# A change to a kernel

A Trainium2 kernel in raw Bass. Each change is traced through the code before it is run; then its result is given, and at the end why.

## The inputs

From the reference program:

~~~python
D_MODEL = 2048
BATCH = 1
SEQ = 256
DEPTH = 1
D_RNN = 2048
RNN_BLOCKS = 16
RNN_BLOCK_W = D_RNN // RNN_BLOCKS
CONV_W = 4
LRU_C = 8.0
HEAD_DIM = 128
HEADS_PER_GROUP = 8
DILATED_GROUPS = ((128, 1), (512, 4), (2048, 16))
N_GROUPS = len(DILATED_GROUPS)
N_ATTN_HEADS = N_GROUPS * HEADS_PER_GROUP
D_QKV = N_ATTN_HEADS * HEAD_DIM
D_ATTN_OUT = HEADS_PER_GROUP * HEAD_DIM
ATTN_BLOCK = 128
ROPE_THETA = 500000.0
ROT_DIM = HEAD_DIM // 4
NORM_EPS = 1e-6
SPLIT_SIZES = (D_RNN, D_RNN, D_QKV, D_QKV, D_QKV, D_ATTN_OUT, D_MODEL, D_MODEL)
D_IN_TOTAL = 2 * D_RNN + 3 * D_QKV + D_ATTN_OUT + 2 * D_MODEL
DEPTH_2 = 2
CTX_LEN = 256
GRID_W = 64
D_MIX = D_MODEL
ATT_WIDTH = D_MIX // 2
POOL_WIDTH = D_MIX // 4
CONV_WIDTH = D_MIX - ATT_WIDTH - POOL_WIDTH
ATT_HEADS = 8
ATT_HD = ATT_WIDTH // (2 * ATT_HEADS)
ATT_VD = 2 * ATT_HD
POOL_WINDOWS = (2, 4, 8, 16)
POOL_GROUPS = len(POOL_WINDOWS)
POOL_GD = POOL_WIDTH // POOL_GROUPS
CONV_K = 31
Q_BLOCK = 128
EPS = 1e-6
def setup_inputs(seed=0):
    out = dict(first_inputs(seed))
    for name, value in second_inputs(seed + 1).items():
        if name != "x":
            out[name + "_2"] = value
    return out
def setup_inputs(seed=0):
    import zlib
    import numpy as np
    out = dict(_drawn_inputs(seed))
    spreads = {}
    factors = {'b_rg': 8.0,
     'b_ig': 8.0,
     'ln_post_g': 3.881,
     'b_mod_2': 4.352,
     'norm_g_2': 5.092,
     'lambda_q1_2': 6.335,
     'lambda_k1_2': 6.06,
     'lambda_q2_2': 7.448,
     'lambda_k2_2': 64.0,
     'subln_g_2': 23.649,
     'pool_scale_2': 8.0,
     'b_dw_2': 34.087,
     'conv_ln_g_2': 32.185,
     'conv_ln_b_2': 64.0}
    for name, (base, spread) in spreads.items():
        noise = np.random.default_rng([zlib.crc32(name.encode()), seed]).standard_normal(out[name].shape)
        drawn = base * np.exp(spread * noise) if base else spread * noise
        out[name] = jnp.asarray(drawn.astype(out[name].dtype))
    for name, factor in factors.items():
        out[name] = (out[name] * factor).astype(out[name].dtype)
    return out
~~~

## The kernel

This version passes the check below. Parts that the changes do not touch are left out, as marked.

~~~python
from contextlib import ExitStack
import math
import concourse.bass as bass
from concourse import mybir
F32 = mybir.dt.float32
F32R = mybir.dt.float32r
ALU = mybir.AluOpType
ACT = mybir.ActivationFunctionType
AX = mybir.AxisListType
ds = bass.ds
P = 128
T = 256
NT = T // P
D = 2048
KT = D // P
CH = 512
EPS = 1e-6
D_RNN = 2048
HG = 8
# ... lines 20 to 24 left out
AG_COL = V_COL + D_QKV
GR_COL = AG_COL + HG * P
GA_COL = GR_COL + D
TAPS1 = 4
SCALE1 = float(P) ** -0.5
LK, SK = 4, 2
NLOAD, NSPLIT = 4, 4
IT1 = 4
# ... lines 33 to 40 stand in the diff
HP = H2 // 2
POOL_W = D // 4
GD = POOL_W // 4
TAPS2 = 31
HALO = TAPS2 // 2
PADW = 16
# ... lines 47 to 54 left out
        self.sem, self.base, self.n = sem, 0, 0
    def link(self, ins):
        ins.then_inc(self.sem, 1)
        self.n += 1
        return self.base + self.n
    def wait(self, eng, value=None):
# ... lines 61 to 63 left out
        self.per = per
# ... lines 65 to 68 left out
def build_program(nc, t, out):
    with ExitStack() as ctx:
        KB = 1024
        base = nc.sbuf_base + (-nc.sbuf_base) % 64
        def at(name, off, shape, dt=F32):
            return nc.alloc_sbuf_tensor_at(name, shape, dt, offset=base + off)
        def sem(name):
            return ctx.enter_context(nc.semaphore(name))
        raw = at("raw", 0, [P, NLOAD, LK, CH])
        w_hi = at("w_hi", 32 * KB, [P, NSPLIT, SK, CH], F32R)
        w_lo = at("w_lo", 48 * KB, [P, NSPLIT, SK, CH], F32R)
# ... lines 80 to 82 left out
        cols_b = at("cols_b", c0 + 1024, [P, P])
# ... lines 84 to 90 left out
        h_hi = at("h_hi", regH, [P, KT, T], F32R)
        h_lo = at("h_lo", regH + 16 * KB, [P, KT, T], F32R)
        u_hi = at("u_hi", regU, [P, KT, T], F32R)
        u_lo = at("u_lo", regU + 16 * KB, [P, KT, T], F32R)
        o_hi = at("o_hi", regO, [P, HG, T], F32R)
        o_lo = at("o_lo", regO + 8 * KB, [P, HG, T], F32R)
        rt = 152 * KB
# ... lines 98 to 110 left out
        sg = at("sg", o3, [P, 4, T])
# ... lines 112 to 119 left out
        m_hi = at("m_hi", rt, [P, KT, T], F32R)
        m_lo = at("m_lo", rt + 16 * KB, [P, KT, T], F32R)
        sig = at("sig", rt + 32 * KB, [P, NT, CH])
        mm = at("mm", rt + 36 * KB, [P, NT, CH])
        mt = at("mt", rt + 40 * KB, [P, NT, CH])
# ... lines 125 to 127 left out
        y_tc = at("y_tc", regU, [P, NT, D])
        x_res = at("x_res", regU + 16 * KB, [P, NT, D])
        g_bc = at("g_bc", regO, [P, D])
        rows_a = at("rows_a", rt + 24 * KB, [P, P])
        rows_b = at("rows_b", rt + 24 * KB + 512, [P, P])
# ... lines 133 to 150 stand in the diff
        stg = at("stg", rt, [P, NT, CH])
        stg2 = at("stg2", rt + 4 * KB, [P, NT, CH])
# ... lines 153 to 178 left out
        gbc = at("gbc", rt + 8 * KB, [P, D])
        ytmp = at("ytmp", rt, [P, NT, CH])
# ... lines 181 to 187 stand in the diff
        LAM, NRM, CV, CCV, BDW, PSC = 0, 16, 48, 64, 80, 88
        raw_ready = [sem(f"raw_ready{i}") for i in range(NLOAD)]
        hi_ready, lo_ready, split_used = (sem(n) for n in ("hi_ready", "lo_ready", "split_used"))
        const_in, x_in, rows_in = sem("const_in"), sem("x_in"), sem("rows_in")
        colsT, cols_ready, sp_ready, spn_ready = sem("colsT"), sem("cols_ready"), sem("sp_ready"), sem("spn_ready")
# ... lines 193 to 196 left out
        roped, qkT_ps, qkT_sb, scores_ps, masked, negmax, probs = (
            sem(n) for n in ("roped", "qkT_ps", "qkT_sb", "scores_ps", "masked", "negmax", "probs"))
        pT_ps, pT_sb, pv_ps, og_ready, oT_ps, oT_hi, oT_lo = (
            sem(n) for n in ("pT_ps", "pT_sb", "pv_ps", "og_ready", "oT_ps", "oT_hi", "oT_lo"))
# ... lines 201 to 203 left out
        gate_read, branch_read, merged, mT_ps, m_hi_r, m_lo_r = (
            sem(n) for n in ("gate_read", "branch_read", "merged", "mT_ps", "m_hi_r", "m_lo_r"))
        y_dve, y_act, out_done = sem("y_dve"), sem("y_act"), sem("out_done")
# ... lines 207 to 212 left out
            def at(self, name, value):
                use = self.use - (name == "roped")
                return self.sems[name], self.totals[name] * use + value
# ... lines 216 to 223 stand in the diff
            xr_in=32, ev_act=STRAIGHT + 2 * HP, ev_dve=STRAIGHT + 2 * HP,
# ... lines 225 to 230 left out
        STREAMS = [("c0", 0, 1, False, True), ("x0", 0, 0, True, True), ("c1", 1, 1, False, False), ("x1", 1, 0, True, True)]
        whole = uses("s", WHOLE, 3)
        ST = [whole[0], whole[1], uses("ctx", dict(xr_in=32, ev_act=4, ev_dve=4, kT_ps=2, kT_sb=4), 1)[0], whole[2]]
        w1 = t["w_in"][0]
        def ktiles(w, lg, cols):
            return w[lg * LK * P:(lg + 1) * LK * P, cols].rearrange("(k p) n -> p k n", p=P)
        def load(sp, lg0, n, first_use, pieces):
            slot = n % NLOAD
            if not first_use:
# ... lines 240 to 250 stand in the diff
            return pieces
        class Turns:
            def __init__(self, start, turn, per):
                assert start % 8 == 0 and per % 8 == 0
                self.sg = start + turn * per
                self.lg = start // 2 + turn * (per // 2)
                self.uses = start // 8 + turn * (per // 8)
        def hi(act, q, n, fresh=False):
            slot = (n // 2) % NLOAD
            if n % 2 == 0:
                act.wait_ge(raw_ready[slot], 32 * (q.uses + n // 8 + 1))
            if not fresh:
                act.wait_ge(split_used, q.sg + (n - NSPLIT + 1))
            act.activation(w_hi[:, n % NSPLIT], raw[:, slot, (n % 2) * SK:(n % 2) * SK + SK],
                           ACT.Copy).then_inc(hi_ready, 1)
        def lo(dve, q, n):
            slot = (n // 2) % NLOAD
            dve.wait_ge(hi_ready, q.sg + (n + 1))
            dve.tensor_tensor(w_lo[:, n % NSPLIT], raw[:, slot, (n % 2) * SK:(n % 2) * SK + SK],
                              w_hi[:, n % NSPLIT].bitcast(F32), ALU.subtract).then_inc(lo_ready, 1)
        def products(pe, q, n, pair, k0, a_hi, a_lo, start, stop):
            pe.wait_ge(lo_ready, q.sg + (n + 1))
            s = n % NSPLIT
            for k in range(SK):
                for m in range(NT):
                    tok = slice(m * P, (m + 1) * P)
                    b, e = start and k == 0, stop and k == SK - 1
                    pe.matmul(acc[pair][m][:, :], a_hi[:, k0 + k, tok], w_hi[:, s, k], start=b, stop=False)
                    pe.matmul(acc[pair][m][:, :], a_hi[:, k0 + k, tok], w_lo[:, s, k], start=False, stop=False)
                    last = pe.matmul(acc[pair][m][:, :], a_lo[:, k0 + k, tok], w_hi[:, s, k], start=False, stop=e)
            last.then_inc(split_used, 1)
        Q1 = lambda turn: Turns(0, turn, SG1)
# ... lines 283 to 299 stand in the diff
        lam_init = [0.8 - 0.6 * math.exp(-0.3 * l) for l in range(LAYERS)]
        block = ctx.enter_context(nc.Block())
        @block.sync
        def _(sp):
# ... lines 304 to 325 left out
            def iteration(it, first):
# ... lines 327 to 332 left out
                for c in range(CH1):
                    for g in range(4):
                        if c in ranges:
                            cols = [ds(b + 256 * it, 256) for b in ranges[c]]
                            pieces = two_ranges(w1, g, cols)
                        else:
                            pieces = halves(w1, g, ds((0 if c == 0 else D_RNN) + CH * it, CH))
                        load(sp, q.lg, 4 * c + g, first and c == 0, pieces)
                    if c == 0:
                        gate_weights(it, first)
# ... lines 343 to 366 stand in the diff
                if not whole:
                    for c in range(4):
                        for g in range(4):
                            load(sp, QA(s).lg, 4 * c + g, False, halves(w, g, slice(K2 + CH * c, K2 + CH * (c + 1))))
                    return
                for c, col in enumerate((AC, BC, UP, GP, GC)):
                    for g in range(4):
                        load(sp, QA(s).lg, 4 * c + g, False, halves(w, g, slice(col, col + CH)))
                with sp.Fori(0, HP) as p:
                    for c, cols in enumerate(((0, K2), (V2, G2))):
                        for g in range(4):
                            load(sp, QP(s, p).lg, 4 * c + g, False, two_ranges(w, g, [ds(b + 256 * p, 256) for b in cols]))
                with sp.Fori(0, NCH // 2) as i2:
# ... lines 380 to 402 stand in the diff
                    pool.wait_ge(y_act, NCH)
                else:
                    pool.wait_ge(*ST[1].at("res", 2 * NCH * NT))
                    pool.wait_ge(*ST[1].at("sink", 32))
                    pool.wait_ge(*ST[1].at("conv", 4))
                pool.dma_start(rows_c[0:TAPS2 * 4, :], t["w_dw_2"][l].rearrange("j (k p) -> (j k) p", p=P)).then_inc(M["wdw_in"], 16)
                for i, name in enumerate(("lambda_q1_2", "lambda_k1_2", "lambda_q2_2", "lambda_k2_2")):
# ... lines 410 to 425 stand in the diff
                    pool.wait_ge(y_dve, NCH + NT)
                    for m in range(NT):
                        pool.dma_start(x_mid[m * P:(m + 1) * P, :], x_res[:, m]).then_inc(x1_out, 16)
                    src = t["ctx_2"][0]
                elif s == 1:
                    pool.wait_ge(x1_out, 32)
                    src = x_mid
                elif s == 2:
                    src = c_mid
# ... lines 435 to 451 left out
                def link(ins):
                    nonlocal n
                    ins.then_inc(S["win"], 1)
                    n += 1
                    pool.wait_ge(*S.at("win", n))
# ... lines 457 to 477 left out
            def ends(s):
# ... lines 479 to 483 left out
                pool.dma_start(lng[:, :], t["conv_ln_g_2"][l:l + 1].to_broadcast([P, CH])).then_inc(S["fin_in"], 16)
                pool.dma_start(lnb[:, :], t["conv_ln_b_2"][l:l + 1].to_broadcast([P, CH])).then_inc(S["fin_in"], 16)
                pool.wait_ge(*S.at("yc_lo", 1))
                src = t["ctx_2"][0] if s == 0 else x_mid
# ... lines 488 to 495 stand in the diff
                    dst = out
                else:
                    pool.wait_ge(*S.at("res", 2 * NCH * NT))
                    dst = c_mid if s == 0 else x_mid
# ... lines 500 to 506 stand in the diff
            ends(0)
            source(1)
# ... lines 509 to 515 stand in the diff
# ... lines 516 to 518 left out
        def _(pe):
# ... lines 520 to 675 left out
            pe.wait_ge(u_lo_r, IT1)
            def t_merged(n):
                pe.wait_ge(merged, 2 * n + 2)
                for j in range(4):
                    for m in range(NT):
# ... lines 681 to 745 stand in the diff
# ... lines 746 to 757 left out
            def stream(s):
# ... lines 759 to 914 left out
                with pe.Fori(0, NCH // 2) as i2:
                    q = QO(s, i2)
                    for half in range(2):
                        if half == 0:
                            pe.wait_ge(*S.at("res", 2 * NT * (2 * i2)))
                        else:
# ... lines 921 to 934 stand in the diff
# ... lines 935 to 938 left out
        def _(act):
# ... lines 940 to 1066 left out
            softmax_exp(last_it)
# ... lines 1068 to 1094 stand in the diff
                act.activation(xr[:, m], y_tc[:, m], ACT.Square, accum_out=small[:, m:m + 1]).then_inc(ss_ready, 1)
            act.wait_ge(ms_ready, 2)
# ... lines 1097 to 1114 stand in the diff
                S = ST[s]
# ... lines 1116 to 1134 left out
            def stream(s):
# ... lines 1136 to 1269 left out
                act.activation(u_hi[:, 12:16, :], ycv[:, :, :], ACT.Copy).then_inc(S["yc_hi"], 1)
                with act.Fori(0, NCH // 2) as i2:
                    for n in range(16):
                        hi(act, QO(s, i2), n)
# ... lines 1274 to 1289 stand in the diff
            stream(3)
            act.wait_ge(*ST[3].at("res", 2 * NCH * NT))
# ... lines 1292 to 1296 left out
        def _(dve):
# ... lines 1298 to 1332 left out
            def seq(ins):
                step.link(ins)
                step.wait(dve)
# ... lines 1336 to 1505 left out
            row_max(last_it)
# ... lines 1507 to 1542 stand in the diff
                step.link(dve.scalar_tensor_tensor(out=y_tc[:, m], in0=y_tc[:, m], scalar=small[:, 6 + m:7 + m],
                                                   in1=g_bc[:, :], op0=ALU.mult, op1=ALU.mult))
            step.wait(dve)
            for m in range(NT):
# ... lines 1547 to 1572 stand in the diff
                dve.tensor_reduce(sm[:, 0:2], lamv[:, 0:4:2], AX.X, ALU.add).then_inc(M["lam_p"], 1)
                dve.wait_ge(*M.at("lam_e", 1))
                seq(dve.tensor_tensor(sm[:, 4:5], sm[:, 3:4], sm[:, 2:3], ALU.subtract))
                seq(dve.tensor_scalar(sm[:, 4:5], sm[:, 4:5], lam_init[l], None, ALU.subtract))
# ... lines 1577 to 1585 stand in the diff
                for n in range(32):
                    lo(dve, q, n)
                    if n in (11, 19):
                        c = n // 8 - 1
                        dve.wait_ge(split_used, STR_SG[s] + 8 * (c + 1))
# ... lines 1591 to 1598 left out
            def stream(s):
# ... lines 1600 to 1651 left out
                    dve.tensor_tensor(u_lo[:, k, :], pair_of(X[2]), u_hi[:, k, :].bitcast(F32), ALU.subtract).then_inc(S["o_lo"], 1)
# ... lines 1653 to 1805 left out
                def residual(n, half):
# ... lines 1807 to 1809 left out
                        dve.tensor_tensor(ytmp[:, m], acc[half][m][:, :], gbc[:, c], ALU.mult).then_inc(S["res"], 1)
                    dve.wait_ge(*S.at("res", 2 * NT * n + NT))
                    for m in range(NT):
                        dve.tensor_tensor(xo[:, m, c], xo[:, m, c], ytmp[:, m], ALU.add).then_inc(S["res"], 1)
                with dve.Fori(0, NCH // 2) as i2:
                    for n in range(16):
                        lo(dve, QO(s, i2), n)
# ... lines 1817 to 1828 stand in the diff
            stream(3)
# ... lines 1830 to 1835 left out
def constants():
# ... lines 1837 to 1854 left out
    tok = np.arange(T)
    ang2 = np.stack([(p.astype(np.float32)[:, None] * inv2[None, :]).astype(np.float32) for p in (tok // 64, tok % 64)], 1)
    axial = np.stack([np.cos(ang2), np.sin(ang2)]).astype(np.float32)
    axial = np.ascontiguousarray(axial.reshape(2, NT, P, 32).transpose(2, 0, 1, 3))
    select = np.array([[1, 0], [0, 1], [1, 0], [0, 1], [1, 1]], np.float32)
    half = np.array([1, 2, 4, 8])[:, None]
    count = np.minimum(tok[None, :] + half, T) - np.maximum(tok[None, :] - half, 0)
    recip = (np.float32(1.0) / count.astype(np.float32)).astype(np.float32)[None]
    return {"axial_table": axial, "mod_select": select, "window_reciprocals": recip, "identity": np.eye(P, dtype=np.float32), "rope_table": rope, "dilated_masks": masks}
# ... lines 1864 to 1881 left out
~~~

## The check

Each version is built for the chip and then run in the instruction-level simulator with its race detector on. The run must end, and the outputs must be finite and agree with the reference within bounds. A version can fail by a data race, a semaphore race, a deadlock, NaN or inf, wrong values, a read of memory that it has not written, or a refusal by the build. The simulator fills memory that was never written with NaN and refuses most reads of bytes that still belong to an earlier tile.

## Change 1, to the kernel above

~~~diff
--- before.py
+++ after.py
@@ -33,8 +33,20 @@
 CH1 = 7
 SG1 = CH1 * KT // SK
 LG1 = SG1 // 2
-SG2 = 28
 NCH = D // CH
+BIG2, MODS2 = 28, 48
+SG2 = BIG2 + MODS2
+MCH = 12
+ORDER2 = []
+for _g in range(SG2 // 2):
+    _big = [k * (SG2 // 2 - 1) // (BIG2 // 2) for k in range(BIG2 // 2)]
+    _n = sum(p < _g for p in _big)
+    ORDER2 += [(_g in _big, 2 * (_n if _g in _big else _g - _n) + j) for j in range(2)]
+BODY2 = [(big, i + half * (0 if big else MODS2)) for half in range(2) for big, i in ORDER2]
+def big_at(half, i):
+    return half * SG2 + ORDER2.index((True, i))
+def mod_at(c):
+    return BODY2.index((False, 8 * c + 7))
 LAYERS = 2
 ATT = D // 2
 H2 = 8
@@ -133,18 +145,18 @@
         cm = c0 + 1792
         wdw = at("wdw", cm, [P, TAPS2 * 4])
         rope2 = at("rope2", cm + 512, [P, 2, NT, 32])
-        modcol = at("modcol", cm + 1024, [P, 3 * KT, 2])
-        acol = at("acol", cm + 1408, [P, KT])
-        sel = at("sel", cm + 1472, [P, 2])
-        smod = at("smod", cm + 1536, [P, KT, 4], F32R)
-        scs = at("scs", cm + 1792, [P, 2 * KT])
-        lamv = at("lamv", cm + 1920, [P, 4, 64])
-        subln2 = at("subln2", cm + 2944, [P, 2, P])
-        sm = at("sm", cm + 3968, [P, 64])
-        bns = at("bns", cm + 4224, [P, NT, 6])
+        modcol = at("modcol", cm + 1024, [P, LAYERS * 2 * KT, 2])
+        acol = at("acol", cm + 1536, [P, KT])
+        sel = at("sel", cm + 1600, [P, 2])
+        smod = at("smod", cm + 1664, [P, KT, 4], F32R)
+        scs = at("scs", cm + 1920, [P, 2 * KT])
+        lamv = at("lamv", cm + 2048, [P, 4, 64])
+        subln2 = at("subln2", cm + 3072, [P, 2, P])
+        sm = at("sm", cm + 4096, [P, 64])
+        bns = at("bns", cm + 4352, [P, NT, 6])
         rows_c = at("rows_c", rt + 50 * KB, [P, P])
-        modchunk = at("modchunk", rt + 32 * KB, [P, 2, CH])
-        mrow = at("mrow", rt + 36 * KB, [P, 2, CH])
+        modchunk = at("modchunk", rt + 44 * KB, [P, 2, CH])
+        mrow = at("mrow", rt + 48 * KB, [P, 2, CH])
         kc = at("kc", regO, [P, H2, T])
         vc = at("vc", regO + 8 * KB, [P, NT, H2 * P])
         H = KB // 2
@@ -181,7 +193,7 @@
         fbc = at("fbc", regO, [P, D])
         x_mid = nc.dram_tensor("x_mid", (T, D), F32, kind="Internal").ap()
         c_mid = nc.dram_tensor("c_mid", (T, D), F32, kind="Internal").ap()
-        m_mid = nc.dram_tensor("m_mid", (2, 3 * D), F32, kind="Internal").ap()
+        m_mid = nc.dram_tensor("m_mid", (LAYERS, 2, D), F32, kind="Internal").ap()
         acc = [[ctx.enter_context(nc.psum_tensor(f"acc{a}{b}", [P, CH], F32)) for b in range(NT)] for a in range(2)]
         X = [ctx.enter_context(nc.psum_tensor(f"aux{a}", [P, CH], F32)) for a in range(4)]
         LNPRE, CONVW, CONVB, BRG, BIG = 0, 16, 80, 96, 112
@@ -216,8 +228,10 @@
         def uses(prefix, totals, count):
             sems = {n: sem(f"{prefix}_{n}") for n in totals}
             return [Signals(sems, totals, i) for i in range(count)]
-        MOD = uses("mod", dict(bias_in0=16 * 6, bias_in1=16 * 6, chunk=12, cols_ps=12, rows_ps=12, cols=12, rows=12, rows_out0=16 * 6, rows_out1=16 * 6,
-                               wdw_in=16, wdw_ps=1, small_in=96, lam_p=1, lam_e=1), LAYERS)
+        mod_chunk, mod_sel, mod_read = sem("mod_chunk"), sem("mod_sel"), sem("mod_read")
+        bias_in = [sem(f"bias_in{i}") for i in range(2)]
+        gate_out = [sem(f"gate_out{i}") for i in range(2)]
+        MOD = uses("mod", dict(wdw_in=16, wdw_ps=1, small_in=96, lam_p=1, lam_e=1), LAYERS)
         cv_sig, smod_r = sem("cv_sig"), sem("smod_r")
         cm_in, x1_out, res1_in, final_in = sem("cm_in"), sem("x1_out"), sem("res1_in"), sem("final_in")
         WHOLE = dict(
@@ -240,11 +254,10 @@
                 sp.wait_ge(lo_ready, 2 * (lg0 + n - NLOAD) + 2)
             for dst, src in pieces(slot):
                 sp.dma_start(dst, src).then_inc(raw_ready[slot], 16)
+        def whole_rows(src):
+            return lambda slot: [(raw[:, slot, 2 * j:2 * j + 2, :], src[:, 2 * j:2 * j + 2, :]) for j in (1, 0)]
         def halves(w, lg, cols):
-            def pieces(slot):
-                src = ktiles(w, lg, cols)
-                return [(raw[:, slot, 2 * j:2 * j + 2, :], src[:, 2 * j:2 * j + 2, :]) for j in (1, 0)]
-            return pieces
+            return whole_rows(ktiles(w, lg, cols))
         def two_ranges(w, lg, cols):
             def pieces(slot):
                 return [(raw[:, slot, :, 256 * j:256 * (j + 1)], ktiles(w, lg, cols[j])) for j in range(2)]
@@ -283,17 +296,14 @@
         S2 = IT1 * SG1
         Q2 = lambda turn: Turns(S2, turn, 2 * SG2)
         S3 = S2 + NCH * SG2
-        Q3 = lambda turn: Turns(S3, turn, 8)
+        Q3 = Turns(S3, 0, 8)
         at_sg = S3 + NCH * 8
-        MOD_SG, STR_SG = [], []
+        STR_SG = []
         for k in range(LAYERS):
-            MOD_SG.append(at_sg)
-            at_sg += 12 * 8
             for whole in (True, True) if k == 0 else (False, True):
                 STR_SG.append(at_sg)
                 at_sg += (STRAIGHT * 8 + HP * SGP + NCH * 8) if whole else 4 * 8
         END_SG = at_sg
-        QM = lambda l, i2: Turns(MOD_SG[l], i2, 16)
         QA = lambda s: Turns(STR_SG[s], 0, 8)
         QP = lambda s, p: Turns(STR_SG[s] + STRAIGHT * 8, p, SGP)
         QO = lambda s, i2: Turns(STR_SG[s] + STRAIGHT * 8 + HP * SGP, i2, 16)
@@ -343,24 +353,22 @@
             iteration(0, True)
             with sp.Fori(1, IT1) as it:
                 iteration(it, False)
-            def out_chunk(q, half, n):
-                for i, (w, count, col) in enumerate(((w1, 4, GR_COL), (t["w_rnn_out"][0], 4, 0),
-                                                     (w1, 4, GA_COL), (t["w_attn_out"][0], 2, 0))):
-                    at0 = (0, 4, 8, 12)[i]
-                    for g in range(count):
-                        load(sp, q.lg, 14 * half + at0 + g, False, halves(w, g, ds(col + CH * n, CH)))
             with sp.Fori(0, NCH // 2) as i2:
-                for half in range(2):
-                    out_chunk(Q2(i2), half, 2 * i2 + half)
-            with sp.Fori(0, NCH) as n:
+                for g in range(SG2):
+                    big, i = BODY2[2 * g]
+                    if big:
+                        k = i // 2
+                        w, col = ((w1, GR_COL), (t["w_rnn_out"][0], 0), (w1, GA_COL), (t["w_attn_out"][0], 0))[k // 4]
+                        n = 2 * i2 + 2 * g // SG2
+                        pieces = halves(w, k % 4, ds(col + CH * n, CH))
+                    else:
+                        c, k = i // 8, i // 2 % 4
+                        rows = t["w_mod_2"][ds(i2, 1), LK * P * k:LK * P * (k + 1), CH * c:CH * (c + 1)]
+                        pieces = whole_rows(rows.rearrange("l (k p) n -> p (l k) n", p=P))
+                    load(sp, Q2(i2).lg, g, False, pieces)
+            for n in range(NCH):
                 for g in range(4):
-                    load(sp, Q3(n).lg, g, False, halves(t["w_o"][0], g, ds(CH * n, CH)))
-            def modulation(l):
-                w = t["w_mod_2"][l]
-                with sp.Fori(0, 6) as i2:
-                    for half in range(2):
-                        for g in range(4):
-                            load(sp, QM(l, i2).lg, 4 * half + g, False, halves(w, g, ds(CH * (2 * i2 + half), CH)))
+                    load(sp, Q3.lg, 4 * n + g, False, halves(t["w_o"][0], g, slice(CH * n, CH * (n + 1))))
             def stream(s):
                 _, l, kind, _, whole = STREAMS[s]
                 w = t["w_in_2"][l]
@@ -380,23 +388,32 @@
                     for half in range(2):
                         for g in range(4):
                             load(sp, QO(s, i2).lg, 4 * half + g, False, halves(t["w_out_2"][l], g, ds(CH * (2 * i2 + half), CH)))
-            modulation(0)
-            stream(0)
-            stream(1)
-            modulation(1)
-            stream(2)
-            stream(3)
+            for s in range(len(STREAMS)):
+                stream(s)
         @block.gpsimd
         def _(pool):
             pool.wait_ge(xn_ready, 2)
             pool.memset(rx[:, :, 0:PAD], 0.0).then_inc(pad_ready, 1)
+            pool.wait_ge(oT_lo, IT1)
+            pool.dma_start(rope2[:, :, :, :], t["axial_table"]).then_inc(cm_in, 16)
+            pool.dma_start(sel[0:5, :], t["mod_select"]).then_inc(cm_in, 16)
+            with pool.Fori(0, LAYERS) as l:
+                def gate_rows(c):
+                    pool.wait_ge(mod_read, MCH * l + c + 1)
+                    pool.dma_start(m_mid[ds(l, 1), :, CH * (c - 8):CH * (c - 7)].rearrange("l v n -> (l v) n"),
+                                   mrow[0:2, c % 2, :]).then_inc(gate_out[c % 2], 16)
+                for c in range(MCH):
+                    pool.wait_ge(mod_sel, MCH * l + max(c - 1, 0))
+                    pool.dma_start(modchunk[4:5, c % 2, :], t["b_mod_2"][ds(l, 1), CH * c:CH * (c + 1)]).then_inc(bias_in[c % 2], 16)
+                    if c >= 10:
+                        gate_rows(c - 2)
+                gate_rows(10)
+                gate_rows(11)
             pool.wait_ge(split_used, S3)
             pool.dma_start(g_bc[:, :], t["ln_post_g"].to_broadcast([P, D])).then_inc(res1_in, 16)
             for m in range(NT):
                 pool.dma_start(x_res[:, m], t["x"][0][m * P:(m + 1) * P, :]).then_inc(res1_in, 16)
-            pool.dma_start(rope2[:, :, :, :], t["axial_table"]).then_inc(cm_in, 16)
-            pool.dma_start(sel[0:5, :], t["mod_select"]).then_inc(cm_in, 16)
-            def modulation(l):
+            def layer_vectors(l):
                 M = MOD[l]
                 if l == 0:
                     pool.wait_ge(y_dve, NCH)
@@ -410,16 +427,6 @@
                     pool.dma_start(lamv[:, i], t[name][l:l + 1].to_broadcast([P, 64])).then_inc(M["small_in"], 16)
                 for i in range(2):
                     pool.dma_start(subln2[:, i], t["subln_g_2"][l:l + 1].to_broadcast([P, P])).then_inc(M["small_in"], 16)
-                for n in range(12):
-                    if n >= 2:
-                        pool.wait_ge(*M.at("rows_ps", n - 1))
-                    pool.dma_start(modchunk[4:5, n % 2, :], t["b_mod_2"][l:l + 1, CH * n:CH * (n + 1)]).then_inc(M[f"bias_in{n % 2}"], 16)
-                    if n >= 2:
-                        pool.wait_ge(*M.at("rows", n - 1))
-                        pool.dma_start(m_mid[:, CH * (n - 2):CH * (n - 1)], mrow[0:2, n % 2, :]).then_inc(M[f"rows_out{n % 2}"], 16)
-                for n in (12, 13):
-                    pool.wait_ge(*M.at("rows", n - 1))
-                    pool.dma_start(m_mid[:, CH * (n - 2):CH * (n - 1)], mrow[0:2, n % 2, :]).then_inc(M[f"rows_out{n % 2}"], 16)
             def source(s):
                 S = ST[s]
                 if s == 0:
@@ -488,8 +495,8 @@
                 for m in range(NT):
                     pool.dma_start(xo[:, m], src[m * P:(m + 1) * P, :]).then_inc(S["res_in"], 16)
                 for i in range(2):
-                    pool.wait_ge(*MOD[l].at(f"rows_out{i}", 16 * 6))
-                pool.dma_start(gbc[:, :], m_mid[kind:kind + 1, 2 * D:3 * D].to_broadcast([P, D])).then_inc(S["res_in"], 16)
+                    pool.wait_ge(gate_out[i], 16 * 2 * LAYERS)
+                pool.dma_start(gbc[:, :], m_mid[l, kind:kind + 1, :].to_broadcast([P, D])).then_inc(S["res_in"], 16)
                 if s == 3:
                     pool.dma_start(fbc[:, :], t["final_g_2"].rearrange("(a n) -> a n", a=1).to_broadcast([P, D])).then_inc(final_in, 16)
                     pool.wait_ge(*S.at("res", 2 * NCH * NT + 2))
@@ -500,7 +507,7 @@
                 for m in range(NT):
                     pool.dma_start(dst[m * P:(m + 1) * P, :], xo[:, m]).then_inc(S["sink"], 16)
                 pool.wait_ge(*S.at("sink", 32))
-            modulation(0)
+            layer_vectors(0)
             source(0)
             windows(0)
             pairs(0)
@@ -509,7 +516,7 @@
             windows(1)
             pairs(1)
             ends(1)
-            modulation(1)
+            layer_vectors(1)
             source(2)
             source(3)
             windows(3)
@@ -681,65 +688,75 @@
                         last = pe.transpose(X[j // 2][:, (2 * (j % 2) + m) * P:(2 * (j % 2) + m + 1) * P],
                                             mm[:, m, j * P:(j + 1) * P], ident[:, :])
                 last.then_inc(mT_ps, 1)
+            def mod_products(i2, q, n, i):
+                c, g, s = i // 8, i % 8, n % NSPLIT
+                if g == 0:
+                    pe.wait_ge(mod_chunk, MCH * i2 + max(c - 1, 0))
+                pe.wait_ge(lo_ready, q.sg + (n + 1))
+                for k in range(SK):
+                    a, x = smod[:, 2 * g + k, :], X[2 + c % 2][0:4, :]
+                    pe.matmul(x, a, w_hi[:, s, k], start=g == 0 and k == 0, stop=False)
+                    last = pe.matmul(x, a, w_lo[:, s, k], start=False, stop=g == 7 and k == 1)
+                last.then_inc(split_used, 1)
+            def mod_sums(i2, c, merged_before):
+                pe.wait_ge(mod_chunk, MCH * i2 + c + 1)
+                pe.wait_ge(bias_in[c % 2], 16 * (MCH // 2 * i2 + c // 2 + 1))
+                pe.wait_ge(mod_read, MCH * i2 + c)
+                pe.wait_ge(m_lo_r, 2 * (2 * i2 + merged_before))
+                pe.wait_ge(cm_in, 32)
+                if c < 8:
+                    for j in range(4):
+                        last = pe.matmul(X[0][:, 2 * j:2 * j + 2], modchunk[0:5, c % 2, j * P:(j + 1) * P], sel[0:5, :],
+                                         start=True, stop=True)
+                else:
+                    last = pe.matmul(X[0][0:2, :], sel[0:5, :], modchunk[0:5, c % 2, :], start=True, stop=True)
+                last.then_inc(mod_sel, 1)
+            pe.wait_ge(smod_r, 1)
+            SUMS, TM = 6, 5
             with pe.Fori(0, NCH // 2) as i2:
-                for half in range(2):
-                    q = Q2(i2)
-                    chunk = 2 * i2 + half
-                    n = SG2 * half
-                    for i, (a, b, count) in enumerate(((h_hi, h_lo, 8), (u_hi, u_lo, 8), (h_hi, h_lo, 8), (o_hi, o_lo, 4))):
-                        pe.wait_ge((gate_read, branch_read)[i % 2], 2 * chunk + i // 2)
-                        for g in range(count):
-                            products(pe, q, n, i % 2, 2 * g, a, b, g == 0, g == count - 1)
-                            n += 1
-                    pe.wait_ge(m_lo_r, 2 * chunk)
-                    t_merged(chunk)
+                q = Q2(i2)
+                def sides(n):
+                    for half in range(2):
+                        if n == big_at(half, BIG2 - 1) + TM:
+                            pe.wait_ge(mod_read, MCH * i2 + sum(mod_at(c) + SUMS < n for c in range(MCH)))
+                            pe.wait_ge(m_lo_r, 2 * (2 * i2 + half))
+                            t_merged(2 * i2 + half)
+                    for c in range(MCH):
+                        if n == mod_at(c) + SUMS:
+                            mod_sums(i2, c, sum(big_at(h, BIG2 - 1) + TM <= n for h in range(2)))
+                for n, (big, i) in enumerate(BODY2):
+                    sides(n)
+                    if not big:
+                        mod_products(i2, q, n, i)
+                        continue
+                    part, g = i // 8, i % 8
+                    a, b = ((h_hi, h_lo), (u_hi, u_lo), (h_hi, h_lo), (o_hi, o_lo))[part]
+                    if g == 0:
+                        pe.wait_ge((gate_read, branch_read)[part % 2], 2 * (2 * i2 + n // SG2) + part // 2)
+                    products(pe, q, n, part % 2, 2 * g, a, b, g == 0, i in (7, 15, 23, 27))
+                for n in range(2 * SG2, 2 * SG2 + 16):
+                    sides(n)
             pe.wait_ge(m_lo_r, 2 * NCH)
-            with pe.Fori(0, NCH) as n:
-                q = Q3(n)
-                pe.wait_ge(y_dve, n)
-                pe.wait_ge(y_act, n)
+            for n in range(NCH):
+                if n >= 2:
+                    pe.wait_ge(y_dve, n - 1)
+                    pe.wait_ge(y_act, n - 1)
                 for g in range(8):
-                    products(pe, q, g, 0, 2 * g, m_hi, m_lo, g == 0, g == 7)
+                    products(pe, Q3, 8 * n + g, n % 2, 2 * g, m_hi, m_lo, g == 0, g == 7)
             def eight(x0, src, of):
                 for j in range(4):
                     for m in range(NT):
                         last = pe.transpose(X[x0 + j // 2][:, (2 * (j % 2) + m) * P:(2 * (j % 2) + m + 1) * P],
                                             src[:, m, j * P:(j + 1) * P], ident[:, :])
                 return last
-            def modulation(l):
+            def layer_vectors(l):
                 M = MOD[l]
                 pe.wait_ge(*M.at("wdw_in", 16))
-                if l == 0:
-                    pe.wait_ge(m_lo_r, 2 * NCH)
-                    pe.wait_ge(cm_in, 32)
-                    pe.wait_ge(y_dve, NCH)
-                    pe.wait_ge(y_act, NCH)
-                    pe.wait_ge(smod_r, 1)
-                else:
-                    pe.wait_ge(*ST[1].at("res", 2 * NCH * NT))
+                pe.wait_ge(m_lo_r, 2 * NCH) if l == 0 else pe.wait_ge(*ST[1].at("res", 2 * NCH * NT))
+                pe.wait_ge(mod_read, MCH * LAYERS)
+                pe.wait_ge(y_dve, NCH)
+                pe.wait_ge(y_act, NCH)
                 pe.transpose(X[3][:, 0:TAPS2 * 4], rows_c[0:TAPS2 * 4, :], ident[0:TAPS2 * 4, 0:TAPS2 * 4]).then_inc(M["wdw_ps"], 1)
-                with pe.Fori(0, 6) as i2:
-                    q = QM(l, i2)
-                    for half in range(2):
-                        n = 2 * i2 + half
-                        for g in range(8):
-                            sgn = 8 * half + g
-                            pe.wait_ge(lo_ready, q.sg + (sgn + 1))
-                            s = sgn % NSPLIT
-                            for k in range(SK):
-                                a = smod[:, 2 * g + k, :]
-                                pe.matmul(acc[half][0][0:4, :], a, w_hi[:, s, k], start=g == 0 and k == 0, stop=False)
-                                last = pe.matmul(acc[half][0][0:4, :], a, w_lo[:, s, k], start=False, stop=g == 7 and k == 1)
-                            last.then_inc(split_used, 1)
-                        pe.wait_ge(*M.at("chunk", n + 1))
-                        pe.wait_ge(*M.at(f"bias_in{half}", 16 * (i2 + 1)))
-                        pe.wait_ge(*M.at("cols", n))
-                        pe.wait_ge(*M.at("rows", n))
-                        for j in range(4):
-                            last = pe.matmul(X[0][:, 2 * j:2 * j + 2], modchunk[0:5, half, j * P:(j + 1) * P], sel[0:5, :],
-                                             start=True, stop=True)
-                        last.then_inc(M["cols_ps"], 1)
-                        pe.matmul(X[1][0:2, :], sel[0:5, :], modchunk[0:5, half, :], start=True, stop=True).then_inc(M["rows_ps"], 1)
             def context_keys(s):
                 S = ST[s]
                 q = QA(s)
@@ -921,14 +938,14 @@
                             pe.wait_ge(*S.at("res", 2 * NT * (2 * i2)))
                         for g in range(8):
                             products(pe, q, 8 * half + g, half, 2 * g, u_hi, u_lo, g == 0, g == 7)
-            modulation(0)
+            layer_vectors(0)
             norm_transposes(8)
             pe.wait_ge(nlo, 16)
             stream(0)
             norm_transposes(16)
             pe.wait_ge(nlo, 24)
             stream(1)
-            modulation(1)
+            layer_vectors(1)
             norm_transposes(24)
             pe.wait_ge(nlo, 32)
             context_keys(2)
@@ -1068,27 +1085,43 @@
             pT_copy(last_it, 0)
             pT_copy(last_it, 1)
             oT_copy(last_it)
+            act.wait_ge(masked, 6 * IT1)
+            act.activation(scs[:, :], cols_b[:, CV:CV + 2 * KT], ACT.Sigmoid).then_inc(cv_sig, 1)
             with act.Fori(0, NCH // 2) as i2:
-                for half in range(2):
-                    chunk = 2 * i2 + half
-                    for n in range(SG2 * half, SG2 * half + SG2):
-                        hi(act, Q2(i2), n)
-                        r = n - SG2 * half
-                        if r in (9, 25):
-                            i = (r - 9) // 16
-                            act.wait_ge(split_used, S2 + SG2 * chunk + 16 * i + 8)
-                            act.wait_ge(branch_read, 2 * chunk + i)
-                            act.activation(sig[:, 0], acc[0][0][:, :], ACT.Sigmoid)
-                            act.activation(sig[:, 1], acc[0][1][:, :], ACT.Sigmoid).then_inc(gate_read, 1)
-                    for j in range(2):
-                        act.wait_ge(mT_ps, chunk + 1)
-                        act.activation(m_hi[:, ds(4 * chunk + 2 * j, 2), :], X[j][:, :].rearrange("p (a c) -> p a c", a=2),
-                                       ACT.Copy).then_inc(m_hi_r, 1)
-            with act.Fori(0, NCH) as n:
-                for g in range(8):
-                    hi(act, Q3(n), g)
-                act.wait_ge(split_used, S3 + 8 * n + 8)
-                act.activation(y_tc[:, 1, ds(CH * n, CH)], acc[0][1][:, :], ACT.Copy).then_inc(y_act, 1)
+                q = Q2(i2)
+                def sides(n):
+                    for half in range(2):
+                        chunk = 2 * i2 + half
+                        for i in range(2):
+                            end = big_at(half, 16 * i + 7)
+                            if n == end + 2:
+                                act.wait_ge(split_used, q.sg + (end + 1))
+                                act.wait_ge(branch_read, 2 * chunk + i)
+                                act.activation(sig[:, 0], acc[0][0][:, :], ACT.Sigmoid)
+                                act.activation(sig[:, 1], acc[0][1][:, :], ACT.Sigmoid).then_inc(gate_read, 1)
+                        if n == big_at(half, BIG2 - 1) + 8:
+                            for j in range(2):
+                                act.wait_ge(mT_ps, chunk + 1)
+                                act.activation(m_hi[:, ds(4 * chunk + 2 * j, 2), :], X[j][:, :].rearrange("p (a c) -> p a c", a=2),
+                                               ACT.Copy).then_inc(m_hi_r, 1)
+                    for c in range(8, MCH):
+                        if n == mod_at(c) + 9:
+                            act.wait_ge(mod_sel, MCH * i2 + c + 1)
+                            act.wait_ge(gate_out[c % 2], 16 * (2 * i2 + (c - 8) // 2))
+                            act.activation(mrow[0:2, c % 2, :], X[0][0:2, :], ACT.Copy).then_inc(mod_read, 1)
+                for n in range(2 * SG2):
+                    hi(act, q, n)
+                    sides(n)
+                for n in range(2 * SG2, 2 * SG2 + 16):
+                    sides(n)
+            for n in range(8 * NCH):
+                hi(act, Q3, n)
+                if n >= 8 and n % 8 == 2:
+                    c = n // 8 - 1
+                    act.wait_ge(split_used, S3 + 8 * c + 8)
+                    act.activation(y_tc[:, 1, CH * c:CH * (c + 1)], acc[c % 2][1][:, :], ACT.Copy).then_inc(y_act, 1)
+            act.wait_ge(split_used, S3 + 8 * NCH)
+            act.activation(y_tc[:, 1, CH * (NCH - 1):], acc[1][1][:, :], ACT.Copy).then_inc(y_act, 1)
             act.wait_ge(y_dve, NCH)
             act.wait_ge(y_act, NCH)
             for m in range(NT):
@@ -1097,18 +1130,8 @@
             act.activation(small[:, 4:6], small[:, 2:4], ACT.Sqrt).then_inc(sd_ready, 1)
             def pair_of(x, v):
                 return x[:, :].rearrange("p (a c) -> p a c", a=2)
-            def modulation(l):
+            def layer_vectors(l):
                 M = MOD[l]
-                if l == 0:
-                    act.activation(scs[:, :], cols_b[:, CV:CV + 2 * KT], ACT.Sigmoid).then_inc(cv_sig, 1)
-                with act.Fori(0, 6) as i2:
-                    for half in range(2):
-                        n = 2 * i2 + half
-                        for g in range(8):
-                            hi(act, QM(l, i2), 8 * half + g)
-                        act.wait_ge(*M.at("rows_ps", n + 1))
-                        act.wait_ge(*M.at(f"rows_out{half}", 16 * i2))
-                        act.activation(mrow[0:2, half, :], X[1][0:2, :], ACT.Copy).then_inc(M["rows"], 1)
                 act.wait_ge(*M.at("lam_p", 1))
                 act.activation(sm[:, 2:4], sm[:, 0:2], ACT.Exp).then_inc(M["lam_e"], 1)
             def context_keys(s):
@@ -1274,16 +1297,16 @@
             def normal(s):
                 norm_stats(s + 2, *ST[s].at("xr_in", 32))
                 norm_hi(s + 1)
-            modulation(0)
+            layer_vectors(0)
             act.wait_ge(y_dve, NCH + NT)
-            act.wait_ge(split_used, MOD_SG[0])
+            act.wait_ge(split_used, STR_SG[0])
             normal(0)
             stream(0)
             act.wait_ge(split_used, STR_SG[1])
             normal(1)
             stream(1)
-            modulation(1)
-            act.wait_ge(split_used, MOD_SG[1])
+            layer_vectors(1)
+            act.wait_ge(split_used, STR_SG[2])
             normal(2)
             context_keys(2)
             normal(3)
@@ -1507,36 +1530,62 @@
             gate_o(last_it, 0)
             gate_o(last_it, 1)
             o_low(last_it)
+            dve.wait_ge(cv_sig, 1)
+            seq(dve.tensor_tensor(scs[:, :], scs[:, :], cols_b[:, CV:CV + 2 * KT], ALU.mult))
+            sv = scs[:, :].rearrange("p (v k) -> p k v", v=2)
+            seq(dve.tensor_copy(smod[:, :, 0:2], sv))
+            dve.tensor_tensor(smod[:, :, 2:4], sv, smod[:, :, 0:2].bitcast(F32), ALU.subtract).then_inc(smod_r, 1)
             with dve.Fori(0, NCH // 2) as i2:
                 step.enter(i2, 2 * 2)
-                for half in range(2):
-                    chunk = 2 * i2 + half
-                    for n in range(SG2 * half, SG2 * half + SG2):
-                        lo(dve, Q2(i2), n)
-                        if n - SG2 * half == 18:
-                            dve.wait_ge(split_used, S2 + SG2 * chunk + 16)
+                q = Q2(i2)
+                def sides(n):
+                    for half in range(2):
+                        chunk = 2 * i2 + half
+                        end = big_at(half, 15)
+                        if n == end + 3:
+                            dve.wait_ge(split_used, q.sg + (end + 1))
                             dve.wait_ge(gate_read, 2 * chunk + 1)
                             dve.wait_ge(mT_ps, chunk)
                             step.link(dve.tensor_tensor(mm[:, 0], sig[:, 0], acc[1][0][:, :], ALU.mult))
                             dve.tensor_tensor(mm[:, 1], sig[:, 1], acc[1][1][:, :], ALU.mult).then_inc(branch_read, 1)
-                    dve.wait_ge(split_used, S2 + SG2 * chunk + 28)
-                    dve.wait_ge(gate_read, 2 * chunk + 2)
-                    step.link(dve.tensor_tensor(mt[:, 0], sig[:, 0], acc[1][0][:, :], ALU.mult))
-                    dve.tensor_tensor(mt[:, 1], sig[:, 1], acc[1][1][:, :], ALU.mult).then_inc(branch_read, 1)
-                    dve.wait_ge(branch_read, 2 * chunk + 2)
-                    for m in range(NT):
-                        dve.tensor_tensor(mm[:, m], mm[:, m], mt[:, m], ALU.add).then_inc(merged, 1)
-                    for j in range(2):
-                        dve.wait_ge(m_hi_r, 2 * chunk + j + 1)
-                        k = ds(4 * chunk + 2 * j, 2)
-                        dve.tensor_tensor(m_lo[:, k, :], X[j][:, :].rearrange("p (a c) -> p a c", a=2),
-                                          m_hi[:, k, :].bitcast(F32), ALU.subtract).then_inc(m_lo_r, 1)
+                        end = big_at(half, BIG2 - 1)
+                        if n == end + 3:
+                            dve.wait_ge(split_used, q.sg + (end + 1))
+                            dve.wait_ge(gate_read, 2 * chunk + 2)
+                            step.link(dve.tensor_tensor(mt[:, 0], sig[:, 0], acc[1][0][:, :], ALU.mult))
+                            dve.tensor_tensor(mt[:, 1], sig[:, 1], acc[1][1][:, :], ALU.mult).then_inc(branch_read, 1)
+                            dve.wait_ge(branch_read, 2 * chunk + 2)
+                            for m in range(NT):
+                                dve.tensor_tensor(mm[:, m], mm[:, m], mt[:, m], ALU.add).then_inc(merged, 1)
+                        if n == end + 9:
+                            for j in range(2):
+                                dve.wait_ge(m_hi_r, 2 * chunk + j + 1)
+                                k = ds(4 * chunk + 2 * j, 2)
+                                dve.tensor_tensor(m_lo[:, k, :], X[j][:, :].rearrange("p (a c) -> p a c", a=2),
+                                                  m_hi[:, k, :].bitcast(F32), ALU.subtract).then_inc(m_lo_r, 1)
+                    for c in range(MCH):
+                        if n == mod_at(c) + 3:
+                            dve.wait_ge(split_used, q.sg + (mod_at(c) + 1))
+                            dve.wait_ge(mod_sel, MCH * i2 + max(c - 1, 0))
+                            dve.tensor_copy(modchunk[0:4, c % 2, :], X[2 + c % 2][0:4, :]).then_inc(mod_chunk, 1)
+                        if c < 8 and n == mod_at(c) + 9:
+                            dve.wait_ge(mod_sel, MCH * i2 + c + 1)
+                            dve.tensor_copy(modcol[:, ds(2 * KT * i2 + 4 * c, 4), :],
+                                            X[0][:, 0:8].rearrange("p (a c) -> p a c", a=4)).then_inc(mod_read, 1)
+                for n in range(2 * SG2):
+                    lo(dve, q, n)
+                    sides(n)
+                for n in range(2 * SG2, 2 * SG2 + 16):
+                    sides(n)
             step.leave(NCH // 2)
-            with dve.Fori(0, NCH) as n:
-                for g in range(8):
-                    lo(dve, Q3(n), g)
-                dve.wait_ge(split_used, S3 + 8 * n + 8)
-                dve.tensor_copy(y_tc[:, 0, ds(CH * n, CH)], acc[0][0][:, :]).then_inc(y_dve, 1)
+            for n in range(8 * NCH):
+                lo(dve, Q3, n)
+                if n >= 8 and n % 8 == 2:
+                    c = n // 8 - 1
+                    dve.wait_ge(split_used, S3 + 8 * c + 8)
+                    dve.tensor_copy(y_tc[:, 0, CH * c:CH * (c + 1)], acc[c % 2][0][:, :]).then_inc(y_dve, 1)
+            dve.wait_ge(split_used, S3 + 8 * NCH)
+            dve.tensor_copy(y_tc[:, 0, CH * (NCH - 1):], acc[1][0][:, :]).then_inc(y_dve, 1)
             rstd_of(1)
             dve.wait_ge(res1_in, 48)
             for m in range(NT):
@@ -1547,26 +1596,10 @@
                 dve.tensor_tensor(x_res[:, m], x_res[:, m], y_tc[:, m], ALU.add).then_inc(y_dve, 1)
             def pair_of(x):
                 return x[:, :].rearrange("p (a c) -> p a c", a=2)
-            def modulation(l):
+            def layer_vectors(l):
                 M = MOD[l]
-                if l == 0:
-                    dve.wait_ge(cv_sig, 1)
-                    seq(dve.tensor_tensor(scs[:, :], scs[:, :], cols_b[:, CV:CV + 2 * KT], ALU.mult))
-                    sv = scs[:, :].rearrange("p (v k) -> p k v", v=2)
-                    seq(dve.tensor_copy(smod[:, :, 0:2], sv))
-                    dve.tensor_tensor(smod[:, :, 2:4], sv, smod[:, :, 0:2].bitcast(F32), ALU.subtract).then_inc(smod_r, 1)
                 dve.wait_ge(*M.at("wdw_ps", 1))
                 seq(dve.tensor_copy(wdw[:, :], X[3][:, 0:TAPS2 * 4]))
-                with dve.Fori(0, 6) as i2:
-                    for half in range(2):
-                        n = 2 * i2 + half
-                        for g in range(8):
-                            lo(dve, QM(l, i2), 8 * half + g)
-                        dve.wait_ge(split_used, MOD_SG[l] + 8 * n + 8)
-                        dve.wait_ge(*M.at("rows_ps", n))
-                        dve.tensor_copy(modchunk[0:4, half, :], acc[half][0][0:4, :]).then_inc(M["chunk"], 1)
-                        dve.wait_ge(*M.at("cols_ps", n + 1))
-                        dve.tensor_copy(modcol[:, ds(8 * i2 + 4 * half, 4), :], X[0][:, 0:8].rearrange("p (a c) -> p a c", a=4)).then_inc(M["cols"], 1)
                 dve.wait_ge(*M.at("small_in", 96))
                 lv = lamv[:, :, :].rearrange("p (a b) c -> p a b c", a=2)
                 seq(dve.tensor_tensor(lamv[:, 0:4:2], lv[:, :, 0], lv[:, :, 1], ALU.mult))
@@ -1577,9 +1610,9 @@
                 seq(dve.tensor_scalar(subln2[:, :, :], subln2[:, :, :], 1.0 - lam_init[l], None, ALU.mult))
             def normal(s):
                 _, l, kind, _, _ = STREAMS[s]
-                seq(dve.scalar_tensor_tensor(out=acol[:, :], in0=modcol[:, KT:2 * KT, kind], scalar=1.0,
+                seq(dve.scalar_tensor_tensor(out=acol[:, :], in0=modcol[:, (2 * l + 1) * KT:(2 * l + 2) * KT, kind], scalar=1.0,
                                              in1=cols_b[:, NRM + KT * l:NRM + KT * (l + 1)], op0=ALU.add, op1=ALU.mult))
-                norm(s + 1, s + 2, lambda ct: acol[:, ct:ct + 1], lambda ct: modcol[:, ct, kind:kind + 1])
+                norm(s + 1, s + 2, lambda ct: acol[:, ct:ct + 1], lambda ct: modcol[:, 2 * KT * l + ct, kind:kind + 1])
             def context_keys(s):
                 S = ST[s]
                 q = QA(s)
@@ -1817,12 +1850,12 @@
                         if n % 8 == 7:
                             dve.wait_ge(*S.at("res_in", 48))
                             residual(2 * i2 + n // 8, n // 8)
-            modulation(0)
+            layer_vectors(0)
             normal(0)
             stream(0)
             normal(1)
             stream(1)
-            modulation(1)
+            layer_vectors(1)
             normal(2)
             context_keys(2)
             normal(3)
~~~

### Trace

1. The diff in order.
 - Constants: SG2 goes from 28 to 76, and ORDER2, BODY2, big_at and mod_at are new.
 - SBUF: modcol grows to 512 B, its neighbours shift by 128 B, and modchunk and mrow move to rt+44 KB and rt+48 KB.
 - DRAM: m_mid becomes (2, 2, D).
 - Semaphores: mod_chunk, mod_sel, mod_read, bias_in and gate_out replace the per-layer ones.
 - sp: w_mod_2 loads are interleaved into the Q2 loop, and Q3 is unrolled.
 - pool: bias and gate DMAs move ahead of `pool.wait_ge(split_used, S3)`.
 - pe: mod_products uses X[2] and X[3], mod_sums uses X[0], and Q3 alternates acc pairs.
 - act, dve: `sides(n)` schedules, sigmoid and smod earlier, modcol indexed by layer.

2. Schedule numbers. The big groups are k*37//13 = 0,2,5,8,11,14,17,19,22,25,28,31,34,37. So big_at(0,7)=17, big_at(0,15)=39, big_at(0,23)=63 and big_at(0,27)=75; half 1 adds 76. mod_at is 13,25,37,49,61,73,89,101,113,125,137,149. The latest side is 151+9=160, and loops drain to 167, so none is dropped.

3. Slot arithmetic. S2 = 4*56 = 224, the turn is 152, and S3 = 224+304 = 528; all divide by 8, so the Turns assertion holds. Raw uses per turn are 152/8 = 19, matching 76 loads over 4 slots. Q3 has 32 subgroups, ending at 560 = STR_SG[0].

4. Do the X[2] and X[3] accumulators get overwritten early? `pe.wait_ge(mod_chunk, MCH * i2 + max(c - 1, 0))` makes chunk c follow the DVE copy of c-2. For c=1 at i2=1 it asks 12, which covers chunk 11. The first use follows `pe.wait_ge(smod_r, 1)`, behind o_low on dve and behind oT_copy on act through cv_sig. The interleaved acc groups sit in other banks, so their start flags clear nothing here: the Trainium skill's PSUM page confines a clear to one bank and its quadrants.

5. X[0] is shared by mod_sums and t_merged. PE order is sums at 19,31,43,55,67,79, merge at 80, sums at 95,107,119,131,143,155, merge at 156. The merge at 80 asks mod_read 12*i2+6, and the one at 156 asks 12*i2+12. mod_sums(6) asks m_lo_r 2*(2*i2+1), and mod_sums(0) of trip 1 asks 4. Every reader is finished before the next writer.

6. Can that hang? At 80 PE needs mod_read 6, which DVE gives at side 82. lo(82) needs hi(82), which needs split_used of 79 subgroups, and PE has finished 80. At 156 it needs mod_read 12, from act at 158, which needs mod_sel 12 from 155 and gate_out[1] 16*(2*i2+1) from gate_rows(9). Pool issues gate_rows(9) after bias 11, which asks only mod_sel 10. No cycle appears.

7. Gates: act reads acc[0] at 19 and 65, and DVE reads acc[1] at 42 and 78. PE starts part 2 at 44, part 3 at 68, and half 1 parts 0 and 1 at 76 and 98, each behind the matching gate_read or branch_read count. The step count is four links per trip, equal to `step.enter(i2, 2 * 2)`.

8. mod_read is raised by DVE for c<8 and by act for c>=8. Can a wait be met by the wrong one? Sum c waits for mod_read of c, and read c waits for sum c, so increments are totally ordered. The bias DMAs of one parity are likewise one at a time. Closed.

9. Values: modcol column 32*i2+4*c places shift at 0..15 and scale at 16..31 of each layer, as `normal` reads them. Gate chunks 8..11 go to m_mid columns 0..2047, read as `m_mid[l, kind:kind + 1, :]`. The weight row group k covers 512 rows, matching smod columns 2*g+k.

10. Q3: acc[n%2] with y waits n-1 from n=2 protects both pairs. y_tc lies over u_hi, but its first write follows split_used S3+8, after all u products. The new constants end at c0+1792+4352+48 = c0+6192; neighbours past the old end are in left-out lines.

11. The moved buffers. modchunk is rt+44..48 KB and mrow [P, 2, 512] F32 is rt+48..52 KB. `rows_c = at("rows_c", rt + 50 * KB, [P, P])` keeps its place. So mrow slot 1, rt+50..52 KB, shares its first 512 bytes on partitions 0 and 1 with rows_c. Formerly mrow was rt+36..40 KB and clear of it.

12. Is the last reader of mrow slot 1 ordered before the rows_c write? The reader is gate_rows(11) of l=1: `pool.dma_start(m_mid[...], mrow[0:2, c % 2, :]).then_inc(gate_out[c % 2], 16)`, raising gate_out[1] from 48 to 64. Pool then waits split_used S3, issues g_bc and x_res, waits y_dve 4 and y_act 4, and issues `pool.dma_start(rows_c[0:TAPS2 * 4, :], ...)`.

13. Do those waits imply gate_out[1] >= 64? Act's last gate_out[1] wait is at c=11, i2=1: 16*(2+1) = 48, met by the preceding DMA. PE waits on mod_read, which act raises before the gate DMA starts. The first wait for 64 is in `ends`, far after the rows_c write. Nothing printed between depends on that last DMA's completion.

14. Does the shared pool queue supply the order? The Trainium skill's DMA page says nothing orders DMAs across the 16 engines, and that the completion semaphore is the ordering available. A 2-row read and a 124-row write need not spread over engines alike. The read and the write of mrow's bytes are thus unordered, though in time Q3 lies between them.

15. Forecast: arithmetic, bank sharing and progress close. The one open place is the rows_c DMA landing on mrow slot 1 while the final gate row DMA has no awaited completion. It is missing on every schedule, although a checker that takes same-queue DMAs as ordered would not report it. A data race is the likeliest first failure.

Verdict before the run: it fails with a data race (chance of passing: 36 in 100).

### Result

The version failed with a data race.

~~~text
RaceCondition: Single-core race (core 0)
WRITE(rows_c_107) without proper synchronization with prior op READ(mrow_109) that updates gate_out1 to 64, but this WRITE only waited on gate_out1 >= 48. Both are SDMA packets (numbered per (queue, engine) ring, over the whole run, in the order their producers registered them): prior is packets on SWDGE queue 0 (qPoolDynamic) engines 0,1 (#33 on engine 0); current is packets on SWDGE queue 0 (qPoolDynamic) engines 0,1,2,3,4,5,6,7,8,9,10,11,12,13,14,15 (#37 on engine 0): the two DMAs spray these bytes over their engines differently (or the simulator does not know which engine moves which byte  [cut]
Prior Instruction I-3307 :  PL DMACopy out=[dt.float32@m_mid_set:R[Pool_tmp_3305][[2048, 2], [1, 512]], R64[Pool_bcreg1_lo:Pool_bcreg1_hi]] in=[dt.float32@mrow_109_set+512:[[1024, 2], [1, 512]], R64[Pool_bcreg1_lo:Pool_bcreg1_hi]] queue=qPoolDynamic mode=Copy oob_is_err=True cce_op=AluOpType.bypass single_packet=False ant_dge_precooked=False  update:S[gate_out1]+=16
Current Instruction I-3316 :  PL DMACopy wait:S[y_act]>=4 out=[dt.float32@rows_c_107_set:[[128, 124], [1, 128]]] in=[dt.float32@in_w_dw_2_set:[[128, 124], [1, 128]]] queue=qPoolDynamic mode=Copy oob_is_err=True cce_op=AluOpType.bypass single_packet=False ant_dge_precooked=False  update:S[mod_wdw_in]+=16
~~~

## Trying a fix

Steps 11 to 14 found this fault. Prior I-3307 is `gate_rows(11)` reading `mrow` slot 1 and raising `gate_out1` to 64. Current I-3316 is the `rows_c` DMA, ordered only after 48. The gpsimd queue must await both full `gate_out` totals before issuing it.

~~~diff
--- before.py
+++ after.py
@@ -410,4 +410,6 @@
                 gate_rows(10)
                 gate_rows(11)
+            for i in range(2):
+                pool.wait_ge(gate_out[i], 16 * 2 * LAYERS)
             pool.wait_ge(split_used, S3)
             pool.dma_start(g_bc[:, :], t["ln_post_g"].to_broadcast([P, D])).then_inc(res1_in, 16)
~~~

Each parity carries two gate DMAs per layer, so both semaphores end at 64 and the waits can be met without any later instruction. Every later gpsimd DMA, `rows_c` included, then follows the last reads of `mrow`. No space or count changes. The remaining risk is a second fault hidden by the first, such as a left-out buffer that shares bytes with the moved `modchunk` or `mrow`. Chance of passing: 80 in 100.

The patched version passed the check.

The run confirms that awaiting the last gate DMA removes the race and that no second fault shows in the simulator; the patched version was not run on a chip. The patch cures the fault. "must await both" is too strong: `rows_c` meets only slot 1, so gate_out[1] at 64 suffices. The patch also holds the `g_bc` and `x_res` loads behind both semaphores. A wait directly before the `rows_c` load was another place.

## Why change 1 failed

Within one ring, a later packet's write comes after an earlier packet's read; across engines nothing is ordered. The Trainium skill's DMA page leaves the completion semaphore as the order between such DMAs. Before the change, separate addresses protected these lines.

On a chip the order is unguaranteed by that page. All of Q3 lies between the two DMAs, so actual damage looks unlikely; not run.

The trace in hindsight. Steps 11 to 13 decided it and hold: the byte overlap, then the missing wait for the full count. Step 14 rightly looked past the shared queue to the engines, and step 15 hedged on whether the checker would report it; the message settles that. Steps 2, 5, 6 and 7 carry false positions: the printed line divides by `(BIG2 // 2)`, which is 14, not 13. So `big_at(0, 7)`, `big_at(0, 15)`, `big_at(0, 23)` and `big_at(0, 27)` are 15, 37, 59 and 69, and `mod_at` is 13, 25, 39, 51, 65, 75 and then the same plus 76. The merges stand at 74 and 150, before the sums at 81 and 157, and ask for `mod_read` of 12*i2+5 and 12*i2+11. The latest side is still 160, and the conclusions of those steps on bank sharing and progress hold with the right numbers. Step 10 stopped at left-out neighbours of the constants; the patched version leaves those addresses as they were and passes, so no fault there shows in this check. The trace named no second fault.

To carry over. When a buffer is moved in SBUF, intersect its new byte range with that of every other buffer, and for each overlap find what orders the last reads and writes of one use of the bytes before the first access of the next. Where the earlier access is a DMA, look for a wait on its full semaphore count, made by the later access's engine or passed on to it by another, since a shared queue does not supply that order across engines.
